# A change to a kernel

A Trainium2 kernel in Tile. Each change is traced through the code before it is run; then its result is given, and at the end why.

## The inputs

From the reference program:

~~~python
D_MODEL = 1024
BATCH = 1
SEQ = 512
DEPTH = 1
MEM_LEN = 256
EPS = 1e-6
SSD_INNER = 2 * D_MODEL
SSD_HEAD_DIM = 64
SSD_HEADS = SSD_INNER // SSD_HEAD_DIM
SSD_GROUPS = 4
SSD_HPG = SSD_HEADS // SSD_GROUPS
SSD_STATE = 128
SSD_CONV = 5
SSD_CHUNK = 128
SSD_XBC = SSD_INNER + 2 * SSD_GROUPS * SSD_STATE
ATTN_HEAD_DIM = 64
ATTN_Q_HEADS = D_MODEL // ATTN_HEAD_DIM
ATTN_KV_HEADS = 4
ATTN_GQA = ATTN_Q_HEADS // ATTN_KV_HEADS
ATTN_WIDTH = ATTN_Q_HEADS * ATTN_HEAD_DIM
ATTN_KV_WIDTH = ATTN_KV_HEADS * ATTN_HEAD_DIM
ATTN_WINDOW = 128
ATTN_BLOCK = 128
ROPE_THETA = 10000.0
XATTN_HEADS = 4
XATTN_HEAD_DIM = D_MODEL // XATTN_HEADS
FFN_HIDDEN = ((8 * D_MODEL + 3 * 256 - 1) // (3 * 256)) * 256
IN_SPLITS = (SSD_INNER, SSD_XBC, SSD_HEADS, SSD_HEADS, ATTN_WIDTH, ATTN_KV_WIDTH, ATTN_KV_WIDTH, 2 * D_MODEL)
IN_WIDTH = SSD_INNER + SSD_XBC + 2 * SSD_HEADS + ATTN_WIDTH + 2 * ATTN_KV_WIDTH + 2 * D_MODEL
D_MIX = D_MODEL
HGRN_W = D_MIX // 2
HGRN_HEADS = 4
def setup_inputs(seed=0):
    out = dict(first_inputs(seed))
    for name, value in second_inputs(seed + 1).items():
        if name != "x":
            out[name + "_2"] = value
    return out
def setup_inputs(seed=0):
    import zlib
    import numpy as np
    out = dict(_drawn_inputs(seed))
    spreads = {}
    factors = {'ssd_norm_g': 4.028,
     'attn_sink': 8.0,
     'norm_xattn_g': 8.0,
     'norm_mem_g': 8.0,
     'norm_ffn_g': 2.973,
     'ffn1_norm_2': 5.291,
     'mix_norm_2': 2.78,
     'lb_param_2': 8.0,
     'hgrn_out_norm_2': 8.0,
     'xattn_norm_2': 8.0,
     'mem_norm_2': 8.0,
     'ffn2_norm_2': 22.592,
     'final_norm_2': 8.077}
    for name, (base, spread) in spreads.items():
        noise = np.random.default_rng([zlib.crc32(name.encode()), seed]).standard_normal(out[name].shape)
        drawn = base * np.exp(spread * noise) if base else spread * noise
        out[name] = __import__('jax').numpy.asarray(drawn.astype(out[name].dtype))
    for name, factor in factors.items():
        out[name] = (out[name] * factor).astype(out[name].dtype)
    return out
~~~

## The kernel

This version passes the check below. Parts that the changes do not touch are left out, as marked.

~~~python
import numpy as np
import concourse.bass as bass
import concourse.tile as tile
from concourse import mybir
from concourse.alu_op_type import AluOpType as ALU
F = mybir.dt.float32
R = mybir.dt.float32r
I32 = mybir.dt.int32
AF = mybir.ActivationFunctionType
AX = mybir.AxisListType
P = 128
T = 512
D = 1024
KD = D // P
NC = T // P
EPS = 1e-6
FF = 2816
KF = FF // P
MEM = 256
NEG = -1.0e30
CB = 4
LOOKAHEAD = 3
RAW_BUFS = 4
SPLIT_BUFS = 4
A_BUFS = 82
N_CHUNKS = 0
O_Z, O_X, O_B, O_C, O_DTF, O_DTB, O_Q, O_K, O_V, O_G = (
    0, 2048, 4096, 4608, 5120, 5152, 5184, 6208, 6464, 6720)
def _cols(v, n):
    return np.ascontiguousarray(np.asarray(v).reshape(n, P).T)
def _rows(v):
    v = np.asarray(v).reshape(1, -1)
    return np.broadcast_to(v, (P, v.shape[1]))
def _dtrows(f, b):
    f, b = np.asarray(f).reshape(-1), np.asarray(b).reshape(-1)
    return np.concatenate([f, f, b, b]).reshape(P, 1)
VECS = [
# ... lines 38 to 57 left out
def _constants():
    i = np.arange(P)
    c = {}
    c["ident"] = np.eye(P)
    c["upper"] = (i[:, None] <= i[None]).astype(float)
    c["lower"] = (i[:, None] >= i[None]).astype(float)
    c["ones"] = np.ones((P, P))
    r_dir, r_g, r_h = i // 64, (i % 32) // 8, i % 8
    sel = np.zeros((P, 2, 4, 8))
    sel[i, r_dir, r_g, r_h] = 1
    c["csel"] = sel.reshape(P, 64)
    s = np.zeros((P, 2, 4, 2))
    s[i, r_dir, r_g, r_h // 4] = 1
    c["rsel"] = s.reshape(P, 16)
    dl = np.zeros((P, 4))
    dl[i, r_h % 4] = 1
    c["delta"] = dl
    c["maskf"] = np.where(i[None] < i[:, None], NEG, 0.0)
    c["maskb"] = np.where(i[None] > i[:, None], NEG, 0.0)
    j = np.arange(P)
    prev = np.where(j[None] >= i[:, None], 0.0, NEG)
    nxt = np.where(j[None] <= i[:, None], 0.0, NEG)
    c["maska"] = np.concatenate([prev, np.zeros((P, P)), nxt], 1)
    small = ["ident", "upper", "lower", "ones", "csel", "rsel", "delta", "maskf", "maskb", "maska"]
    cst = np.concatenate([c[n] for n in small], 1).astype(np.float32)
    off, o = {}, 0
    for n in small:
        off[n] = (o, c[n].shape[1])
        o += c[n].shape[1]
    half = 32
    inv = (np.float64(10000.0) ** (-np.arange(half, dtype=np.float64) / half)).astype(np.float32)
    ang = np.arange(T, dtype=np.float32)[None, :] * inv[:, None]
    cos, sin = np.cos(ang.astype(np.float64)), np.sin(ang.astype(np.float64))
    rot = np.concatenate([np.tile(cos, (4, 1)), np.concatenate([-sin, sin, -sin, sin], 0)], 1).astype(np.float32)
    lev = []
    for B in LEVELS:
        same = (i[:, None] // (2 * B)) == (i[None] // (2 * B))
        lev.append(same & ((i[:, None] // B) % 2 == 0) & ((i[None] // B) % 2 == 1))
    lev.append(np.eye(P) > 0)
    lev = np.concatenate(lev, 1).astype(np.int32)
    return cst, off, rot, lev
LEVELS = (64, 32, 16, 8, 4, 2, 1)
CST, CST_OFF, ROT, LEV = _constants()
NV = sum(n for _, n, _ in VECS)
def weave(*gens):
    live = [[g, float(max(c, 1)), 0.0] for g, c in gens]
    while live:
        e = min(live, key=lambda q: q[2] / q[1])
        try:
            e[2] += next(e[0]) or 0
        except StopIteration:
            live.remove(e)
def run(g):
    for _ in g:
        pass
class Kernel:
    def __init__(self, tc, ins, out, dbg=None, n_chunks=0):
        self.tc, self.nc, self.ins, self.out = tc, tc.nc, ins, out
        self.blocks, self.hi, self.lo = [], {}, {}
        self.loaded = 0
        self.n_chunks = n_chunks
        self.dbg = dbg
        self.uid = 0
    def nm(self, s):
        self.uid += 1
        return f"{s}_{self.uid}"
    def a(self, name="a", dt=F, n=T):
        return self.act.tile([P, n], dt, name=self.nm(name), tag="a", bufs=A_BUFS)
    def tiny(self, name, n, dt=F):
        return self.sm.tile([P, n], dt, name=self.nm(name), tag="tiny", bufs=48)
    def mm(self, n=T):
        return self.ps.tile([P, n], F, name=self.nm("mm"), tag="mm", bufs=4)
    def ax(self, n=T):
        return self.ps.tile([P, n], F, name=self.nm("ax"), tag="ax", bufs=4)
    def load_chunk(self):
        nc, c = self.nc, self.loaded
        self.loaded += 1
        if c >= self.n_chunks:
            return
        raw = self.wp.tile([P, CB * P], F, name=f"wr{c}", tag="wr", bufs=RAW_BUFS)
        hi = self.wp.tile([P, CB * P], R, name=f"wh{c}", tag="wh", bufs=SPLIT_BUFS)
        lo = self.wp.tile([P, CB * P], R, name=f"wl{c}", tag="wl", bufs=SPLIT_BUFS)
        nc.sync.dma_start(out=raw, in_=self.ins["weights"][c])
        nc.scalar.activation(hi, raw, AF.Copy)
        nc.vector.tensor_tensor(out=lo, in0=raw, in1=hi.bitcast(F), op=ALU.subtract)
        self.hi[c], self.lo[c] = hi, lo
    def wnext(self, specs):
        i, n = len(self.blocks), len(specs)
        c, b = divmod(i, CB)
        assert b + n <= CB
        self.blocks.extend(specs)
        while self.loaded <= c + LOOKAHEAD:
            self.load_chunk()
        s = slice(b * P, (b + n) * P)
        return self.hi[c][:, s], self.lo[c][:, s]
    def mm3(self, out, l, r, first, last):
        mm = self.nc.tensor.matmul
        (lh, ll), (rh, rl) = l, r
        mm(out, lhsT=lh, rhs=rh, start=first, stop=False)
        mm(out, lhsT=ll, rhs=rh, start=False, stop=False)
        mm(out, lhsT=lh, rhs=rl, start=False, stop=last)
    def proj(self, blks, acts, evac, groups=(4,), n=T):
        j, J, K = 0, len(blks), len(acts)
        groups = list(groups)
        while j < J:
            g = min(groups.pop(0) if groups else 1, J - j)
            pts = [self.mm() for _ in range(g)]
            for k in range(K):
                for i in range(g):
                    w = self.wnext([blks[j + i][k]])
                    self.mm3(pts[i][:, :n], w, [x[:, :n] for x in acts[k]], k == 0, k == K - 1)
                yield 3 * g * 213 * n // T
            for i in range(g):
                evac(j + i, pts[i][:, :n])
            j += g
    def proj_t(self, blks, acts, evac, toks):
        K, n = len(acts), len(blks[0]) * P
        pts = [self.mm() for _ in toks]
        for k in range(K):
            w = self.wnext(blks[k])
            for i, c in enumerate(toks):
                x = [v[:, c * P:(c + 1) * P] for v in acts[k]]
                self.mm3(pts[i][:, :n], x, w, k == 0, k == K - 1)
            yield 3 * len(toks) * 213 * n // T
        for i, c in enumerate(toks):
            evac(c, pts[i][:, :n])
    def split(self, x, scale=None, n=T):
        nc = self.nc
        hi, lo = self.a("hi", R), self.a("lo", R)
        hi, lo = hi[:, :n], lo[:, :n]
        if scale is None:
            nc.scalar.activation(hi, x, AF.Copy)
            nc.vector.tensor_tensor(out=lo, in0=x, in1=hi.bitcast(F), op=ALU.subtract)
        else:
            nc.scalar.activation(hi, x, AF.Copy, scale=scale)
            nc.vector.scalar_tensor_tensor(out=lo, in0=x, scalar=scale, in1=hi.bitcast(F),
                                           op0=ALU.mult, op1=ALU.subtract)
        return hi, lo
    def rsqrt(self, v, n):
        nc = self.nc
        r, t, b = self.tiny("r", n), self.tiny("t", n), self.tiny("b", n, I32)
        nc.vector.tensor_scalar(out=b, in0=v.bitcast(I32), scalar1=1, scalar2=None, op0=ALU.logical_shift_right)
        nc.vector.tensor_scalar(out=r.bitcast(I32), in0=b, scalar1=-1.0, scalar2=float(0x5F3759DF),
                                op0=ALU.mult, op1=ALU.add)
        for _ in range(4):
            nc.vector.tensor_tensor(out=t, in0=r, in1=r, op=ALU.mult)
            nc.vector.tensor_tensor(out=t, in0=t, in1=v, op=ALU.mult)
            nc.vector.tensor_scalar(out=t, in0=t, scalar1=-0.5, scalar2=1.5, op0=ALU.mult, op1=ALU.add)
            nc.vector.tensor_tensor(out=r, in0=r, in1=t, op=ALU.mult)
        return r
    class Norm:
        def __init__(self, k, gain, n=T):
            self.k, self.gain, self.n = k, k.vec(gain), n
            self.acts, self.acc = [], None
        def add(self, x):
            k, nc, m, n = self.k, self.k.nc, len(self.acts), self.n
            self.acts.append(k.split(x, self.gain[:, m:m + 1], n))
            sq = k.a("sq")[:, :n]
            nc.scalar.activation(sq, x, AF.Square)
            if self.acc is None:
                self.acc = sq
            else:
                nc.vector.tensor_tensor(out=self.acc, in0=self.acc, in1=sq, op=ALU.add)
        def finish(self, bcast=True):
            k, nc, n = self.k, self.k.nc, self.n
            c = n // P
            pt = k.ax()
            for i in range(c):
                nc.tensor.matmul(pt[:, i:i + 1], lhsT=self.acc[:, i * P:(i + 1) * P], rhs=k.ones[:, 0:1],
                                 start=True, stop=True)
            v = k.tiny("v", c)
            nc.vector.tensor_scalar(out=v, in0=pt[:, :c], scalar1=1.0 / D, scalar2=EPS, op0=ALU.mult, op1=ALU.add)
            r = k.rsqrt(v, c)
            rt = k.keep.tile([P, c], F, name=k.nm("rT"), tag="rT", bufs=4)
            nc.vector.tensor_copy(rt, r)
            rb = None
            if bcast:
                pb = k.ax()
                for i in range(c):
                    nc.tensor.matmul(pb[:, i * P:(i + 1) * P], lhsT=rt[:, i:i + 1].to_broadcast([P, P]),
                                     rhs=k.ident, start=True, stop=True)
                rb = k.a("rb")[:, :n]
                nc.scalar.activation(rb, pb[:, :n], AF.Copy)
            return rt, rb
    def vec(self, name):
        o = 0
        for n, w, _ in VECS:
            if n == name:
                return self.vecs[:, o:o + w]
            o += w
        raise KeyError(name)
    def tt(self, out, a, b, op):
        self.nc.vector.tensor_tensor(out=out, in0=a, in1=b, op=op)
    def build(self, stop=None):
        tc, nc = self.tc, self.nc
        with tc.tile_pool(name="keep", bufs=1) as self.keep, \
                tc.tile_pool(name="act", bufs=1) as self.act, \
                tc.tile_pool(name="wp", bufs=1) as self.wp, \
                tc.tile_pool(name="sm", bufs=1) as self.sm, \
                tc.tile_pool(name="ps", bufs=1, space=bass.MemoryType.PSUM) as self.ps:
            self.setup()
            for name in ("mixer1", "xattn1", "ffn1", "ffn2", "mixer2", "xattn2", "ffn3"):
                getattr(self, name)()
                if self.dbg is not None and name in self.dbg:
                    for m in range(KD):
                        nc.sync.dma_start(out=self.dbg[name][m * P:(m + 1) * P], in_=self.xs[m])
                if name == stop:
                    break
    def setup(self):
        nc = self.nc
        self.xs = []
        self.vecs = self.keep.tile([P, NV], F, name="vecs")
        nc.scalar.dma_start(out=self.vecs, in_=self.ins["vecs"])
        for m in range(KD):
            x = self.a("x")
            (nc.gpsimd if m % 2 else nc.scalar).dma_start(out=x, in_=self.ins["xt"][m * P:(m + 1) * P])
            self.xs.append(x)
        cst = self.keep.tile([P, CST.shape[1]], F, name="cst")
        nc.gpsimd.dma_start(out=cst, in_=self.ins["cst"])
        def c(n):
            o, w = CST_OFF[n]
            return cst[:, o:o + w]
        self.ident, self.upper, self.lower, self.ones = c("ident"), c("upper"), c("lower"), c("ones")
        self.delta = c("delta")
        o = CST_OFF["ident"][0]
        def rounded(n):
            w = CST_OFF[n][1]
            t = self.keep.tile([P, w], R, name=f"r_{n}")
            nc.gpsimd.tensor_copy(t, c(n))
            return t
        self.csel, self.rsel = rounded("csel"), rounded("rsel")
        self.maskf, self.maskb, self.maska = rounded("maskf"), rounded("maskb"), rounded("maska")
        self.ident_r = rounded("ident")
    def wb(self, name, k, c0):
        return [(name, k * P, c0, P, 0)]
    def mixer1(self):
        nc = self.nc
        norm = self.Norm(self, "norm_mix_g")
        for m in range(KD):
            norm.add(self.xs[m])
        self.h = norm.acts
        self.hn = norm
        self.rt = self.rb = None
        self.xs = None
        self.acc = [None] * KD
        run(self.step_sizes())
        run(self.group_inputs(0))
        for g in range(4):
            nxt = [self.group_inputs(g + 1)] if g < 3 else [self.qkv()]
            cost = 112 * 640 if g < 3 else 112 * 640
            if g > 0:
                nxt.append(self.branch_ssd(g - 1))
                cost += 32 * 640
            weave((self.chain(nxt), cost), (self.ssd(g), 33000))
        self.pm = [None] * KD
        weave((self.chain([self.gates_ssd(), self.branch_ssd(3), self.gates_attn(),
                           self.mem_kv("memt", "norm_mem_g", "w_xattn_kv")]), 224 * 640),
              (self.attention(), 80000))
        self.h = None
        run(self.branch_attn())
        self.mix_out()
    def chain(self, gens):
        for g in gens:
            yield from g
    def step_sizes(self):
        nc = self.nc
        blk = [[[("w_in", k * P, O_DTF, 32, 0), ("w_in", k * P, O_DTF, 32, 32),
                 ("w_in", k * P, O_DTB, 32, 64), ("w_in", k * P, O_DTB, 32, 96)] for k in range(KD)]]
        keep = {}
        def evac(j, pt):
            keep["pt"] = pt
        yield from self.proj(blk, self.h, evac, groups=(1,))
        self.rt, self.rb = self.hn.finish()
        pt = keep["pt"]
        bias, alog = self.vec("dt_bias"), self.vec("a_log")
        u, e, mx, t, z = self.a(), self.a(), self.a(), self.a(), self.a()
        self.tt(u, pt, self.rb, ALU.mult)
        nc.scalar.activation(e, u, AF.Abs, bias=bias)
        nc.scalar.activation(e, e, AF.Exp, scale=-1.0)
        nc.vector.tensor_scalar(out=mx, in0=u, scalar1=bias, scalar2=0.0, op0=ALU.add, op1=ALU.max)
        nc.vector.tensor_scalar(out=t, in0=e, scalar1=2.0, scalar2=None, op0=ALU.add)
        nc.vector.reciprocal(out=t, in_=t)
        self.tt(e, e, t, ALU.mult)
        self.tt(z, e, e, ALU.mult)
        nc.vector.tensor_scalar(out=t, in0=z, scalar1=1.0 / 15, scalar2=None, op0=ALU.mult)
        for d in (13, 11, 9, 7, 5, 3):
            nc.vector.scalar_tensor_tensor(out=t, in0=t, scalar=1.0 / d, in1=z, op0=ALU.add, op1=ALU.mult)
        nc.vector.scalar_tensor_tensor(out=t, in0=t, scalar=1.0, in1=e, op0=ALU.add, op1=ALU.mult)
        dt = self.a("dt")
        nc.vector.scalar_tensor_tensor(out=dt, in0=t, scalar=2.0, in1=mx, op0=ALU.mult, op1=ALU.add)
        ea = self.tiny("ea", 1)
        nc.scalar.activation(ea, alog, AF.Exp)
        da = self.a("da")
        nc.vector.tensor_scalar(out=da, in0=dt, scalar1=ea, scalar2=-1.0, op0=ALU.mult, op1=ALU.mult)
        lnd = self.a("lnd")
        nc.vector.tensor_scalar(out=lnd, in0=dt, scalar1=1e-37, scalar2=None, op0=ALU.max)
        nc.scalar.activation(lnd, lnd, AF.Ln)
        pa = self.ax()
        for c in range(NC):
            s = slice(c * P, (c + 1) * P)
            nc.tensor.transpose(pa[:, s], da[:, s], self.ident)
        at = self.a("aT")
        nc.scalar.activation(at, pa, AF.Copy)
        pd = self.ax()
        for c in range(NC):
# ... lines 363 to 372 left out
        H, G = self.a("H", R), self.a("G", R)
# ... lines 374 to 390 left out
        for c in range(NC):
            for lo, tri in ((0, self.upper), (64, self.lower)):
                s = slice(c * P + lo, c * P + lo + 64)
                nc.tensor.matmul(pct[:, s], lhsT=tri, rhs=at[:, s], start=True, stop=True)
        cT = self.a("cT")
        nc.scalar.activation(cT, pct, AF.Copy)
        self.ef = self.a("ef")
        nc.scalar.activation(self.ef, cT, AF.Exp)
        ptot = self.ax()
        nc.tensor.matmul(ptot, lhsT=self.ones, rhs=at, start=True, stop=True)
        self.dec = self.a("dec")
        nc.scalar.activation(self.dec, ptot, AF.Exp)
        self.tt(cT, ptot, cT, ALU.subtract)
        nc.scalar.activation(cT, cT, AF.Exp)
        self.tt(self.wdt, self.wdt, cT, ALU.mult)
    def conv5(self, tile_, pt):
        nc = self.nc
        w, b = self.vec("conv_w"), self.vec("conv_b")
        u, o = self.a("u"), self.a("cv")
        self.tt(u, pt, self.rb, ALU.mult)
        def wt(j):
            return w[:, j * 24 + tile_:j * 24 + tile_ + 1]
        nc.vector.tensor_scalar(out=o, in0=u, scalar1=wt(2), scalar2=b[:, tile_:tile_ + 1], op0=ALU.mult, op1=ALU.add)
        for j in (0, 1, 3, 4):
            d = j - 2
            dst = slice(max(0, -d), T - max(0, d))
            src = slice(max(0, d), T - max(0, -d))
            nc.vector.scalar_tensor_tensor(out=o[:, dst], in0=u[:, src], scalar=wt(j), in1=o[:, dst],
                                           op0=ALU.mult, op1=ALU.add)
        th = self.a("th")
        nc.scalar.activation(th, o, AF.Tanh, scale=0.5)
        y = self.a("cvo")
        nc.vector.scalar_tensor_tensor(out=y, in0=th, scalar=1.0, in1=o, op0=ALU.add, op1=ALU.mult)
        return y
    def transposed(self, x, scale, eng="act"):
        nc = self.nc
        pt = self.ax()
        for c in range(NC):
            s = slice(c * P, (c + 1) * P)
            nc.tensor.transpose(pt[:, s], x[:, s], self.ident)
        y = self.a("tr")
        nc.scalar.activation(y, pt, AF.Copy, scale=scale)
        return y
    def group_inputs(self, g):
        nc = self.nc
        if not hasattr(self, "gi"):
            self.gi = {}
        st = self.gi[g] = {}
        xt = [self.a("XT") for _ in range(NC)]
        st["X"] = xt
        blks = [[self.wb("w_in", k, o + g * P) for k in range(KD)] for o in (O_B, O_C)] + \
               [[self.wb("w_in", k, O_X + g * 512 + j * P) for k in range(KD)] for j in range(4)]
        def evac(j, pt):
            if j == 0:
                st["Bf"] = self.conv5(16 + g, pt)
                st["BT"] = self.transposed(st["Bf"], 0.25)
            elif j == 1:
                st["C"] = self.conv5(20 + g, pt)
                pcb = self.ax()
                for c in range(NC):
                    s = slice(c * P, (c + 1) * P)
                    nc.tensor.matmul(pcb[:, s], lhsT=st["Bf"][:, s], rhs=st["C"][:, s], start=True, stop=True)
                st["CB"] = self.a("CB")
                nc.scalar.activation(st["CB"], pcb, AF.Copy, scale=0.25)
                st["Bf"] = None
            else:
                m = j - 2
                y = self.conv5(g * 4 + m, pt)
                px = self.ax()
                for c in range(NC):
                    s = slice(c * P, (c + 1) * P)
                    nc.tensor.transpose(px[:, s], y[:, s], self.ident)
                for c in range(NC):
                    nc.scalar.activation(xt[c][:, m * P:(m + 1) * P], px[:, c * P:(c + 1) * P], AF.Copy, scale=0.5)
        yield from self.proj(blks, self.h, evac, groups=(4,) if g == 0 else ())
        zs = st["Z"] = [None] * NC
        zb = [[self.wb("w_in", k, O_Z + g * 512 + j * P) for j in range(4)] for k in range(KD)]
        if not hasattr(self, "rth"):
            self.rth = self.keep.tile([P, NC], F, name="rth")
            nc.vector.tensor_scalar(out=self.rth, in0=self.rt, scalar1=0.5, scalar2=None, op0=ALU.mult)
        def evz(c, pt):
            zs[c] = self.silu2_t(pt, self.rt[:, c:c + 1], self.rth[:, c:c + 1])
        yield from self.proj_t(zb, self.h, evz, range(NC))
    def silu2_t(self, pt, r, rh):
        nc = self.nc
        z, th = self.a("z"), self.a("th")
        nc.scalar.activation(z, pt, AF.Copy, scale=r)
        nc.scalar.activation(th, pt, AF.Tanh, scale=rh)
        nc.vector.scalar_tensor_tensor(out=z, in0=th, scalar=1.0, in1=z, op0=ALU.add, op1=ALU.mult)
        return z
    def hb(self, t, c, d, g):
        o = c * P + d * 64 + g * 8
        return t[:, o:o + 8].unsqueeze(2).to_broadcast([P, 8, 64])
    @staticmethod
    def v8(t):
        return t.rearrange("p (h q) -> p h q", h=8)
    def ssd(self, g):
# ... lines 488 to 491 left out
        for d, order in ((0, (0, 1, 2)), (1, (3, 2, 1))):
            prev = None
            for c in order:
                w = self.a("W")
                self.tt(self.v8(w), self.v8(X[c]), self.hb(self.wdt, c, d, g), ALU.mult)
                pt = self.ax()
                nc.tensor.matmul(pt, lhsT=BT[:, c * P:(c + 1) * P], rhs=w, start=True, stop=True)
                h = self.a("Hs")
                if prev is None:
# ... lines 501 to 509 left out
        for c in range(NC):
            s = slice(c * P, (c + 1) * P)
            py = self.ax()
            for half in range(2):
                E = []
# ... lines 515 to 556 left out
        for c in range(NC):
            nc.vector.tensor_scalar(out=v[c], in0=v[c], scalar1=r[:, c:c + 1], scalar2=None, op0=ALU.mult)
        if not hasattr(self, "ys"):
            self.ys = {}
        ys = self.ys[g] = []
        gain = self.vec("ssd_norm_g")
        for m in range(4):
            pt = self.ax()
            for c in range(NC):
                nc.tensor.transpose(pt[:, c * P:(c + 1) * P], v[c][:, m * P:(m + 1) * P], self.ident)
            ys.append(self.split(pt, gain[:, g * 4 + m:g * 4 + m + 1]))
            yield 430
    def branch_ssd(self, g):
        nc = self.nc
        blks = [[self.wb("w_branch_ssd", g * 4 + k, j * P) for k in range(4)] for j in range(KD)]
        def evac(j, pt):
            if g == 0:
                self.acc[j] = self.a("acc")
                nc.scalar.activation(self.acc[j], pt, AF.Copy)
            else:
                self.tt(self.acc[j], self.acc[j], pt, ALU.add)
                if g == 3:
                    nc.vector.scalar_tensor_tensor(out=self.acc[j], in0=self.gs[j], scalar=1.0, in1=self.acc[j],
                                                   op0=ALU.add, op1=ALU.mult)
        yield from self.proj(blks, self.ys.pop(g), evac, groups=())
    def gate(self, o, into):
        def evac(j, pt):
            t = self.a("gate")
            self.tt(t, pt, self.rb, ALU.mult)
            self.nc.scalar.activation(t, t, AF.Tanh, scale=0.5)
            into.append(t)
        blks = [[self.wb("w_in", k, o + j * P) for k in range(KD)] for j in range(KD)]
        yield from self.proj(blks, self.h, evac, groups=())
    def gates_ssd(self):
        self.gs = []
        yield from self.gate(O_G, self.gs)
    def gates_attn(self):
        self.ga = []
        yield from self.gate(O_G + D, self.ga)
    def qkv(self):
        nc = self.nc
        V = self.V = [self.a("V") for _ in range(2)]
        vb = [[self.wb("w_in", k, O_V + j * P) for j in range(2)] for k in range(KD)]
        def evv(c, pt):
            nc.scalar.activation(V[c // 2][:, (c % 2) * 256:(c % 2) * 256 + 256], pt, AF.Copy, scale=self.rt[:, c:c + 1])
        yield from self.proj_t(vb, self.h, evv, range(NC))
        cosr, sinr = self.a("cos"), self.a("sin")
        nc.gpsimd.dma_start(out=cosr, in_=self.ins["rot"][:, 0:T])
        nc.gpsimd.dma_start(out=sinr, in_=self.ins["rot"][:, T:2 * T])
        self.tt(cosr, cosr, self.rb, ALU.mult)
        self.tt(sinr, sinr, self.rb, ALU.mult)
        self.q, self.kd = [], []
        def evac(j, pt):
            u, us, o = self.a("u"), self.a("us"), self.a("rot")
            nc.scalar.activation(u, pt, AF.Copy)
            for b in range(4):
                nc.gpsimd.dma_start(out=us[b * 32:(b + 1) * 32], in_=u[(b ^ 1) * 32:(b ^ 1) * 32 + 32])
            self.tt(o, u, cosr, ALU.mult)
            self.tt(us, us, sinr, ALU.mult)
            self.tt(o, o, us, ALU.add)
            if j < 2:
                for i in range(2):
                    kd = self.a("kd")
                    for e in range(2):
                        nc.gpsimd.dma_start(out=kd[e * 64:(e + 1) * 64], in_=o[i * 64:(i + 1) * 64])
                    self.kd.append(kd)
            else:
                self.q.append(o)
        blks = [[self.wb("w_in", k, o + j * P) for k in range(KD)] for o, n in ((O_K, 2), (O_Q, 8)) for j in range(n)]
        yield from self.proj(blks, self.h, evac, groups=())
    def attention(self):
        nc = self.nc
        sink = self.vec("attn_sink")
        self.at = []
        for kv in range(4):
            hi = [self.a("ath", R) for _ in range(2)]
            lo = [self.a("atl", R) for _ in range(2)]
            for n in range(NC):
# ... lines 635 to 639 left out
                for pair in range(2):
                    qt = self.q[kv * 2 + pair]
                    S = []
# ... lines 643 to 675 left out
                for b in range(b0, b1):
# ... lines 677 to 679 left out
                    T_ = self.a("PT")
# ... lines 681 to 693 left out
    def branch_attn(self):
        nc = self.nc
        blks = [[self.wb("w_branch_attn", k, j * P) for k in range(KD)] for j in range(KD)]
        self.mixed = []
        def evac(j, pt):
            t = self.a("mx")
            nc.vector.scalar_tensor_tensor(out=t, in0=self.ga[j], scalar=1.0, in1=pt, op0=ALU.add, op1=ALU.mult)
            self.tt(t, t, self.acc[j], ALU.add)
            self.mixed.append(self.split(t, 0.5))
        yield from self.proj(blks, self.at, evac)
        self.at = self.q = self.kd = self.V = self.ga = self.gs = self.acc = None
    def residual(self, norm, half=False):
        nc, old = self.nc, self.xs
        new = []
        def evac(j, pt):
            x = self.a("x")
            if half:
                nc.vector.scalar_tensor_tensor(out=x, in0=pt, scalar=0.5, in1=old[j], op0=ALU.mult, op1=ALU.add)
            else:
                self.tt(x, pt, old[j], ALU.add)
            new.append(x)
            if norm is not None:
                norm.add(x)
        return evac, new
    def mix_out(self):
        self.xs = []
        for m in range(KD):
            x = self.a("x")
            self.nc.gpsimd.dma_start(out=x, in_=self.ins["xt"][m * P:(m + 1) * P])
            self.xs.append(x)
        self.norm = self.Norm(self, "norm_xattn_g")
        evac, new = self.residual(self.norm)
        blks = [[self.wb("w_mix_out", k, j * P) for k in range(KD)] for j in range(KD)]
        run(self.proj(blks, self.mixed, evac))
        self.xs, self.mixed = new, None
    def mem_kv(self, name, gain, wname):
        nc = self.nc
        norm = self.Norm(self, gain, n=MEM)
        for m in range(KD):
            x = self.a("mem")[:, :MEM]
            nc.gpsimd.dma_start(out=x, in_=self.ins[name][m * P:(m + 1) * P])
            norm.add(x)
        rt, rb = norm.finish()
        km = []
        def evk(j, pt):
            if j % 2 == 0:
                km.append(self.a("km"))
            self.tt(km[-1][:, (j % 2) * MEM:(j % 2) * MEM + MEM], pt, rb, ALU.mult)
        blks = [[self.wb(wname, k, j * P) for k in range(KD)] for j in range(KD)]
        yield from self.proj(blks, norm.acts, evk, n=MEM)
        vm = []
        for h in range(2):
            vb = [[self.wb(wname, k, D + h * 512 + j * P) for j in range(4)] for k in range(KD)]
            def evv(c, pt):
                v = self.a("vm")
                nc.scalar.activation(v, pt, AF.Copy, scale=rt[:, c:c + 1])
                vm.append(v)
            yield from self.proj_t(vb, norm.acts, evv, range(2))
        self.kvm = km, vm
    def xattn(self, wq, wo, norm_next):
        nc = self.nc
        rt, _ = self.norm.finish(bcast=False)
        h = self.norm.acts
        km, vm = self.kvm
        self.norm = self.kvm = None
        sc = self.keep.tile([P, NC], F, name=self.nm("sc"), tag="sc", bufs=2)
        nc.vector.tensor_scalar(out=sc, in0=rt, scalar1=1.0 / 16, scalar2=None, op0=ALU.mult)
        q = {}
        def evq(j, pt):
            q[j] = self.a("q")
            nc.scalar.activation(q[j], pt, AF.Copy)
        blks = [[self.wb(wq, k, j * P) for k in range(KD)] for j in range(KD)]
        gq = self.proj(blks, h, evq)
# ... lines 767 to 791 left out
        acts = []
# ... lines 793 to 818 left out
        self.norm = norm_next
# ... lines 820 to 823 left out
        self.xs = new
    def xattn1(self):
        self.xattn("w_xattn_q", "w_xattn_out", self.Norm(self, "norm_ffn_g"))
    def xattn2(self):
        self.xattn("w_q_mem_2", "w_o_mem_2", self.Norm(self, "ffn2_norm_2"))
    def ffn_up(self, gate, up):
        nc = self.nc
        _, rb = self.norm.finish()
        h = self.norm.acts
        self.norm = None
# ... lines 834 to 839 left out
        def evac(j, pt):
            i, kind, e = j // 4, (j % 4) // 2, j % 2
            t = self.a("g")
            self.tt(t, pt, rb, ALU.mult)
            if kind == 0:
                nc.scalar.activation(t, t, AF.Silu)
                g_[e] = t
            else:
                self.tt(t, t, g_.pop(e), ALU.mult)
                hs.append(self.split(t))
        run(self.proj(blks, h, evac))
        return hs
    def ffn_down(self, hs, down, norm_next, half):
        self.norm = norm_next
        evac, new = self.residual(norm_next, half)
        blks = [[self.wb(down, k, j * P) for k in range(KF)] for j in range(KD)]
        run(self.proj(blks, hs, evac, groups=()))
        self.xs = new
    def ffn1(self):
        hs = self.ffn_up(("w_ffn_in", 0), ("w_ffn_in", FF))
        self.ffn_down(hs, "w_ffn_out", self.NormNorm(self, "norm_final_g", "ffn1_norm_2"), False)
    def ffn2(self):
        hs = self.ffn_up(("ffn1_gate_2", 0), ("ffn1_up_2", 0))
        self.ffn_down(hs, "ffn1_down_2", self.Norm(self, "mix_norm_2"), True)
    class NormNorm(Norm):
        def __init__(self, k, g1, g2):
            super().__init__(k, g1)
            self.g1 = self.gain
            self.gain = k.keep.tile([P, KD], F, name="g12")
            k.tt(self.gain, self.g1, k.vec(g2), ALU.mult)
            self.acc2 = None
        def add(self, x):
            k, nc, m = self.k, self.k.nc, len(self.acts)
            super().add(x)
            sq = k.a("sq")
            nc.scalar.activation(sq, x, AF.Square, scale=self.g1[:, m:m + 1])
            if self.acc2 is None:
                self.acc2 = sq
            else:
                k.tt(self.acc2, self.acc2, sq, ALU.add)
        def finish(self):
            k, nc = self.k, self.k.nc
            pt = k.ax()
            for i in range(NC):
                for q, acc in enumerate((self.acc, self.acc2)):
                    nc.tensor.matmul(pt[:, q * NC + i:q * NC + i + 1], lhsT=acc[:, i * P:(i + 1) * P],
                                     rhs=k.ones[:, 0:1], start=True, stop=True)
            v1, v2 = k.tiny("v1", NC), k.tiny("v2", NC)
            nc.vector.tensor_scalar(out=v1, in0=pt[:, 0:NC], scalar1=1.0 / D, scalar2=EPS, op0=ALU.mult, op1=ALU.add)
            r1 = k.rsqrt(v1, NC)
            nc.vector.scalar_tensor_tensor(out=v2, in0=pt[:, NC:2 * NC], scalar=1.0 / D, in1=r1,
                                           op0=ALU.mult, op1=ALU.mult)
            k.tt(v2, v2, r1, ALU.mult)
            nc.vector.tensor_scalar(out=v2, in0=v2, scalar1=EPS, scalar2=None, op0=ALU.add)
            r2 = k.rsqrt(v2, NC)
            k.tt(r2, r2, r1, ALU.mult)
            rb = []
            for r in (r2, r1):
                pb = k.ax()
                for i in range(NC):
                    nc.tensor.matmul(pb[:, i * P:(i + 1) * P], lhsT=r[:, i:i + 1].to_broadcast([P, P]),
                                     rhs=k.ident, start=True, stop=True)
                t = k.a("rb")
                nc.scalar.activation(t, pb, AF.Copy)
                rb.append(t)
            new = []
            for m in range(KD):
                x = k.a("x")
                nc.vector.scalar_tensor_tensor(out=x, in0=k.xs[m], scalar=self.g1[:, m:m + 1], in1=rb[1],
                                               op0=ALU.mult, op1=ALU.mult)
                new.append(x)
            k.xs = new
            return None, rb[0]
# ... lines 913 to 929 left out
        def evac(h):
            def f(c, pt):
                x = xt[h, c]
                nc.vector.scalar_tensor_tensor(out=x, in0=pt, scalar=0.5, in1=x, op0=ALU.mult, op1=ALU.add)
                sq = self.a("sq")
                nc.scalar.activation(sq, x, AF.Square, accum_out=ss[c][h])
                if h == 1:
                    v = self.tiny("v", 1)
                    self.tt(v, ss[c][0], ss[c][1], ALU.add)
                    nc.vector.tensor_scalar(out=v, in0=v, scalar1=1.0 / D, scalar2=EPS, op0=ALU.mult, op1=ALU.add)
                    r = self.rsqrt(v, 1)
                    for e in range(2):
                        x = xt[e, c]
                        nc.vector.scalar_tensor_tensor(out=x, in0=x, scalar=r, in1=fg[e], op0=ALU.mult, op1=ALU.mult)
                        (nc.sync if e else nc.scalar).dma_start(out=self.out[c * P:(c + 1) * P, e * T:(e + 1) * T], in_=x)
            return f
# ... lines 946 to 948 left out
    def mixer2(self):
        nc = self.nc
        self.rt, self.rb = self.norm.finish()
        self.h = self.norm.acts
        self.norm = None
        self.rth = self.keep.tile([P, NC], F, name="rth2")
        nc.vector.tensor_scalar(out=self.rth, in0=self.rt, scalar1=0.5, scalar2=None, op0=ALU.mult)
        lev = self.keep.tile([P, LEV.shape[1]], I32, name="lev")
# ... lines 957 to 971 left out
        def evac(j, pt):
            u, th = self.a("u"), self.a("th")
            self.tt(u, pt, self.rb, ALU.mult)
            nc.scalar.activation(th, u, AF.Tanh, scale=0.5)
            if j < 4:
                nc.vector.tensor_scalar(out=th, in0=th, scalar1=hl[:, j:j + 1], scalar2=hc[:, j:j + 1],
                                        op0=ALU.mult, op1=ALU.add)
                kk = self.a("k")
                nc.vector.tensor_scalar(out=kk, in0=th, scalar1=-1.0, scalar2=1.0, op0=ALU.mult, op1=ALU.add)
                k.append(kk)
                lf.append(th)
                if j == 3:
                    for t in lf:
                        nc.scalar.activation(t, t, AF.Ln)
            else:
                nc.vector.scalar_tensor_tensor(out=u, in0=th, scalar=1.0, in1=u, op0=ALU.add, op1=ALU.mult)
                q.append(u)
# ... lines 989 to 992 left out
        def evv(c, pt):
            v = self.a("hv")
            nc.scalar.activation(v, pt, AF.Copy, scale=self.rt[:, c:c + 1])
            self.hv.append(v)
# ... lines 997 to 1004 left out
        acts = self.cv + self.yh
        self.norm = self.Norm(self, "xattn_norm_2")
# ... lines 1007 to 1010 left out
        self.xs = new
    def gate2(self):
        zb = [[self.wb("w_in_2", k, 1536 + j * P) for j in range(4)] for k in range(KD)]
        def evz(c, pt):
            self.hz.append(self.silu2_t(pt, self.rt[:, c:c + 1], self.rth[:, c:c + 1]))
        yield from self.proj_t(zb, self.h, evz, range(NC))
    def conv_branch(self):
# ... lines 1018 to 1022 left out
        def evac(j, pt):
            i, kind = divmod(j, 3)
            if kind == 0:
                cur["u"] = self.a("zc")
                nc.scalar.activation(cur["u"], pt, AF.Copy)
            elif kind == 1:
                m, o = cur.pop("u"), self.a("cv")
                self.tt(m, pt, m, ALU.mult)
                self.tt(m, m, rb2, ALU.mult)
                def wt(t):
                    return w[:, t * 4 + i:t * 4 + i + 1]
                nc.vector.tensor_scalar(out=o, in0=m, scalar1=wt(2), scalar2=None, op0=ALU.mult)
                for t, d in ((1, 1), (0, 2)):
                    nc.vector.scalar_tensor_tensor(out=o[:, d:], in0=m[:, :T - d], scalar=wt(t), in1=o[:, d:],
                                                   op0=ALU.mult, op1=ALU.add)
                cur["o"] = o
            else:
                o = cur.pop("o")
                self.tt(o, pt, o, ALU.mult)
                self.tt(o, o, self.rb, ALU.mult)
                self.cv.append(self.split(o))
        blks = [[self.wb("w_in_2", k, o + i * P) for k in range(KD)] for i in range(4) for o in (2560, 3072, 2048)]
        yield from self.proj(blks, self.h, evac, groups=())
    def hgrn(self, hd):
# ... lines 1047 to 1051 left out
        pb = self.ax()
# ... lines 1053 to 1063 left out
        nc.scalar.activation(kd, kd, AF.Exp, scale=-1.0)
# ... lines 1065 to 1067 left out
        S = self.a("S")
# ... lines 1069 to 1075 left out
        A = self.a("A")
        nc.gpsimd.memset(A, 0.0)
        A4 = A.rearrange("p (c t) -> p c t", c=NC)
        def level(i, l, r):
            pa = self.ax()
            for c in range(NC):
                nc.tensor.matmul(pa[:, cs[c]], lhsT=l[:, cs[c]], rhs=r[:, cs[c]], start=True, stop=True)
            nc.vector.copy_predicated(A4, self.lev[:, i * P:(i + 1) * P].unsqueeze(1).to_broadcast([P, NC, P]),
                                      pa.rearrange("p (c t) -> p c t", c=NC))
        for i, B in enumerate(LEVELS):
            def v(t):
                return t.rearrange("p (n t) -> p n t", t=2 * B)
# ... lines 1088 to 1105 left out
        o, sq = self.a("o"), self.a("sq")
# ... lines 1107 to 1114 left out
        pt = self.ax()
        for c in range(NC):
            nc.tensor.transpose(pt[:, cs[c]], o[:, cs[c]], self.ident)
        if hd == 0:
            self.hg = self.keep.tile([P, 4], F, name="hg")
# ... lines 1120 to 1123 left out
NV = sum(n for _, n, _ in VECS)
WEIGHTS = ["w_in", "w_branch_ssd", "w_branch_attn", "w_mix_out", "w_xattn_q", "w_xattn_kv", "w_xattn_out",
           "w_ffn_in", "w_ffn_out", "ffn1_gate_2", "ffn1_up_2", "ffn1_down_2", "w_in_2", "w_out_2", "w_q_mem_2",
           "w_kv_mem_2", "w_o_mem_2", "ffn2_gate_2", "ffn2_up_2", "ffn2_down_2"]
def pack(blocks, inputs):
    ws = {n: np.asarray(inputs[n])[0] for n in WEIGHTS}
    n = -(-len(blocks) // CB)
    out = np.zeros((n, P, CB, P), np.float32)
    for i, spec in enumerate(blocks):
        for name, r0, c0, w, d in spec:
            out[i // CB, :, i % CB, d:d + w] = ws[name][r0:r0 + P, c0:c0 + w]
    return out.reshape(n, P, CB * P)
def n_blocks():
    k1 = 8 + 6 * 8 * 4 + 8 * 4 * 4 + 2 * 8 + 10 * 8 + 128 + 128 + 64 + 64
    x = 64 + 128 + 64
    f = KF * 8 * 3
    return k1 + 2 * x + 3 * f + 28 * 8 + 64
N_CHUNKS = -(-n_blocks() // CB)
def host_arrays(blocks, inputs):
    a = {}
    a["weights"] = pack(blocks, inputs)
    a["vecs"] = np.ascontiguousarray(np.concatenate([f(inputs) for _, _, f in VECS], 1))
    a["cst"], a["rot"], a["lev"] = CST, ROT, LEV
    a["xt"] = np.ascontiguousarray(np.asarray(inputs["x"])[0].T)
    a["memt"] = np.ascontiguousarray(np.asarray(inputs["mem"])[0].T)
    a["memt_2"] = np.ascontiguousarray(np.asarray(inputs["mem_2"])[0].T)
    a["fgain"] = np.ascontiguousarray(_rows(inputs["final_norm_2"]))
    return a
SHAPES = {"weights": ((N_CHUNKS, P, CB * P), F), "vecs": ((P, NV), F), "cst": (CST.shape, F), "rot": (ROT.shape, F),
          "lev": (LEV.shape, I32), "xt": ((D, T), F), "memt": ((D, MEM), F), "memt_2": ((D, MEM), F),
          "fgain": ((P, D), F)}
def build(nc, stop=None, debug=()):
    ins = {n: nc.dram_tensor(n, s, d, kind="ExternalInput").ap() for n, (s, d) in SHAPES.items()}
    out = nc.dram_tensor("out", (T, D), F, kind="ExternalOutput").ap()
    dbg = {n: nc.dram_tensor("dbg_" + n, (D, T), F, kind="ExternalOutput").ap() for n in debug}
    with tile.TileContext(nc) as tc:
        k = Kernel(tc, ins, out, dbg, N_CHUNKS)
        k.build(stop)
    assert stop or len(k.blocks) == n_blocks(), (len(k.blocks), n_blocks())
    return k.blocks
def kernel(**inputs):
    import concourse.bacc as bacc
    from concourse.bass_utils import run_bass_kernel_spmd
    nc = bacc.Bacc("TRN2", target_bir_lowering=False, num_devices=1)
    blocks = build(nc)
    r = run_bass_kernel_spmd(nc, [host_arrays(blocks, inputs)], core_ids=[0])
    return np.asarray(r.results[0]["out"]).reshape(1, T, D)
~~~

## The check

Each version is built for the chip and then run in the instruction-level simulator with its race detector on. The run must end, and the outputs must be finite and agree with the reference within bounds. A version can fail by a data race, a semaphore race, a deadlock, NaN or inf, wrong values, a read of memory that it has not written, or a refusal by the build. The simulator fills memory that was never written with NaN and refuses most reads of bytes that still belong to an earlier tile. Tile gives a tile its slot at its first write; tiles of one tag take their slots in the order in which the code first writes them, while other ready work may be reordered; a deadlock over slots is found when the kernel is built.

## Change 1, to the kernel above

~~~diff
--- before.py
+++ after.py
@@ -219,26 +219,7 @@
             else:
                 nc.vector.tensor_tensor(out=self.acc, in0=self.acc, in1=sq, op=ALU.add)
         def finish(self, bcast=True):
-            k, nc, n = self.k, self.k.nc, self.n
-            c = n // P
-            pt = k.ax()
-            for i in range(c):
-                nc.tensor.matmul(pt[:, i:i + 1], lhsT=self.acc[:, i * P:(i + 1) * P], rhs=k.ones[:, 0:1],
-                                 start=True, stop=True)
-            v = k.tiny("v", c)
-            nc.vector.tensor_scalar(out=v, in0=pt[:, :c], scalar1=1.0 / D, scalar2=EPS, op0=ALU.mult, op1=ALU.add)
-            r = k.rsqrt(v, c)
-            rt = k.keep.tile([P, c], F, name=k.nm("rT"), tag="rT", bufs=4)
-            nc.vector.tensor_copy(rt, r)
-            rb = None
-            if bcast:
-                pb = k.ax()
-                for i in range(c):
-                    nc.tensor.matmul(pb[:, i * P:(i + 1) * P], lhsT=rt[:, i:i + 1].to_broadcast([P, P]),
-                                     rhs=k.ident, start=True, stop=True)
-                rb = k.a("rb")[:, :n]
-                nc.scalar.activation(rb, pb[:, :n], AF.Copy)
-            return rt, rb
+            return self.k.factor(self.acc, self.n, bcast)
     def vec(self, name):
         o = 0
         for n, w, _ in VECS:
@@ -292,15 +273,12 @@
         return [(name, k * P, c0, P, 0)]
     def mixer1(self):
         nc = self.nc
-        norm = self.Norm(self, "norm_mix_g")
-        for m in range(KD):
-            norm.add(self.xs[m])
-        self.h = norm.acts
-        self.hn = norm
-        self.rt = self.rb = None
+        self.acc = [None] * KD
+        kv = self.mem_kv("memt", "norm_mem_g", "w_xattn_kv")
+        next(kv)
+        self.normalized("norm_mix_g")
         self.xs = None
-        self.acc = [None] * KD
-        run(self.step_sizes())
+        weave((kv, 64 * 320), (self.step_sizes(), 12000))
         run(self.group_inputs(0))
         for g in range(4):
             nxt = [self.group_inputs(g + 1)] if g < 3 else [self.qkv()]
@@ -311,7 +289,7 @@
             weave((self.chain(nxt), cost), (self.ssd(g), 33000))
         self.pm = [None] * KD
         weave((self.chain([self.gates_ssd(), self.branch_ssd(3), self.gates_attn(),
-                           self.mem_kv("memt", "norm_mem_g", "w_xattn_kv")]), 224 * 640),
+                           ]), 160 * 640),
               (self.attention(), 80000))
         self.h = None
         run(self.branch_attn())
@@ -319,6 +297,41 @@
     def chain(self, gens):
         for g in gens:
             yield from g
+    def normalized(self, gain):
+        nc, xs, g = self.nc, self.xs, self.vec(gain)
+        acc = None
+        for x in xs:
+            sq = self.a("sq")
+            nc.scalar.activation(sq, x, AF.Square)
+            if acc is not None:
+                self.tt(sq, acc, sq, ALU.add)
+            acc = sq
+        _, rb = self.factor(acc)
+        self.h = []
+        for m, x in enumerate(xs):
+            t = self.a("h")
+            nc.vector.scalar_tensor_tensor(out=t, in0=x, scalar=g[:, m:m + 1], in1=rb, op0=ALU.mult, op1=ALU.mult)
+            self.h.append(self.split(t))
+    def factor(self, acc, n=T, bcast=True):
+        nc, c = self.nc, n // P
+        pt = self.ax()
+        for i in range(c):
+            nc.tensor.matmul(pt[:, i:i + 1], lhsT=acc[:, i * P:(i + 1) * P], rhs=self.ones[:, 0:1],
+                             start=True, stop=True)
+        v = self.tiny("v", c)
+        nc.vector.tensor_scalar(out=v, in0=pt[:, :c], scalar1=1.0 / D, scalar2=EPS, op0=ALU.mult, op1=ALU.add)
+        r = self.rsqrt(v, c)
+        rt = self.keep.tile([P, c], F, name=self.nm("rT"), tag="rT", bufs=4)
+        nc.vector.tensor_copy(rt, r)
+        rb = None
+        if bcast:
+            pb = self.ax()
+            for i in range(c):
+                nc.tensor.matmul(pb[:, i * P:(i + 1) * P], lhsT=rt[:, i:i + 1].to_broadcast([P, P]),
+                                 rhs=self.ident, start=True, stop=True)
+            rb = self.a("rb")[:, :n]
+            nc.scalar.activation(rb, pb[:, :n], AF.Copy)
+        return rt, rb
     def step_sizes(self):
         nc = self.nc
         blk = [[[("w_in", k * P, O_DTF, 32, 0), ("w_in", k * P, O_DTF, 32, 32),
@@ -327,11 +340,10 @@
         def evac(j, pt):
             keep["pt"] = pt
         yield from self.proj(blk, self.h, evac, groups=(1,))
-        self.rt, self.rb = self.hn.finish()
         pt = keep["pt"]
         bias, alog = self.vec("dt_bias"), self.vec("a_log")
         u, e, mx, t, z = self.a(), self.a(), self.a(), self.a(), self.a()
-        self.tt(u, pt, self.rb, ALU.mult)
+        nc.scalar.activation(u, pt, AF.Copy)
         nc.scalar.activation(e, u, AF.Abs, bias=bias)
         nc.scalar.activation(e, e, AF.Exp, scale=-1.0)
         nc.vector.tensor_scalar(out=mx, in0=u, scalar1=bias, scalar2=0.0, op0=ALU.add, op1=ALU.max)
@@ -407,10 +419,10 @@
         nc = self.nc
         w, b = self.vec("conv_w"), self.vec("conv_b")
         u, o = self.a("u"), self.a("cv")
-        self.tt(u, pt, self.rb, ALU.mult)
+        nc.scalar.activation(u, pt, AF.Copy)
         def wt(j):
             return w[:, j * 24 + tile_:j * 24 + tile_ + 1]
-        nc.vector.tensor_scalar(out=o, in0=u, scalar1=wt(2), scalar2=b[:, tile_:tile_ + 1], op0=ALU.mult, op1=ALU.add)
+        nc.scalar.activation(o, pt, AF.Identity, scale=wt(2), bias=b[:, tile_:tile_ + 1])
         for j in (0, 1, 3, 4):
             d = j - 2
             dst = slice(max(0, -d), T - max(0, d))
@@ -465,11 +477,8 @@
         yield from self.proj(blks, self.h, evac, groups=(4,) if g == 0 else ())
         zs = st["Z"] = [None] * NC
         zb = [[self.wb("w_in", k, O_Z + g * 512 + j * P) for j in range(4)] for k in range(KD)]
-        if not hasattr(self, "rth"):
-            self.rth = self.keep.tile([P, NC], F, name="rth")
-            nc.vector.tensor_scalar(out=self.rth, in0=self.rt, scalar1=0.5, scalar2=None, op0=ALU.mult)
         def evz(c, pt):
-            zs[c] = self.silu2_t(pt, self.rt[:, c:c + 1], self.rth[:, c:c + 1])
+            zs[c] = self.silu2_t(pt, 1.0, 0.5)
         yield from self.proj_t(zb, self.h, evz, range(NC))
     def silu2_t(self, pt, r, rh):
         nc = self.nc
@@ -582,8 +591,7 @@
     def gate(self, o, into):
         def evac(j, pt):
             t = self.a("gate")
-            self.tt(t, pt, self.rb, ALU.mult)
-            self.nc.scalar.activation(t, t, AF.Tanh, scale=0.5)
+            self.nc.scalar.activation(t, pt, AF.Tanh, scale=0.5)
             into.append(t)
         blks = [[self.wb("w_in", k, o + j * P) for k in range(KD)] for j in range(KD)]
         yield from self.proj(blks, self.h, evac, groups=())
@@ -598,13 +606,11 @@
         V = self.V = [self.a("V") for _ in range(2)]
         vb = [[self.wb("w_in", k, O_V + j * P) for j in range(2)] for k in range(KD)]
         def evv(c, pt):
-            nc.scalar.activation(V[c // 2][:, (c % 2) * 256:(c % 2) * 256 + 256], pt, AF.Copy, scale=self.rt[:, c:c + 1])
+            nc.scalar.activation(V[c // 2][:, (c % 2) * 256:(c % 2) * 256 + 256], pt, AF.Copy)
         yield from self.proj_t(vb, self.h, evv, range(NC))
         cosr, sinr = self.a("cos"), self.a("sin")
         nc.gpsimd.dma_start(out=cosr, in_=self.ins["rot"][:, 0:T])
         nc.gpsimd.dma_start(out=sinr, in_=self.ins["rot"][:, T:2 * T])
-        self.tt(cosr, cosr, self.rb, ALU.mult)
-        self.tt(sinr, sinr, self.rb, ALU.mult)
         self.q, self.kd = [], []
         def evac(j, pt):
             u, us, o = self.a("u"), self.a("us"), self.a("rot")
@@ -734,6 +740,7 @@
             nc.gpsimd.dma_start(out=x, in_=self.ins[name][m * P:(m + 1) * P])
             norm.add(x)
         rt, rb = norm.finish()
+        yield 0
         km = []
         def evk(j, pt):
             if j % 2 == 0:
~~~

### Trace

1. The hunks, in order.
 - `Norm.finish` delegates to a new `Kernel.factor`. It uses the same "ax", "tiny", "rT" and "a" tiles.
 - `mixer1` creates `mem_kv` first, advances it once, calls `normalized`, then weaves `(kv, 64 * 320)` with `(self.step_sizes(), 12000)`. Touched: tags "a", "mm" (4), "wr", "wh", "wl" (4 each), and the weight block order.
 - The attention weave loses `mem_kv`, and its cost becomes `160 * 640`.
 - `normalized` and `factor` are new. `self.h` becomes split, fully normalised x.
 - `step_sizes` loses `self.hn.finish()`, and u becomes a Copy of pt.
 - `conv5`: u is a Copy, and o an Identity activation from PSUM.
 - `group_inputs` drops `rth` and passes 1.0 and 0.5. `gate` and `qkv` drop `rb` and `rt`.
 - `mem_kv` gains `yield 0` after `norm.finish()`.

2. `factor`: the body matches the removed one with `k` replaced by `self`. `Norm.finish` passes `self.acc, self.n, bcast`, so for n=256 c=2 and the slices of acc stop at column 256. `NormNorm` has its own `finish`. Nothing in the arithmetic differs.

3. `normalized`: the first `sq` becomes acc. Each later trip writes `self.tt(sq, acc, sq, ALU.add)`, in place on the new tile, element for element. After 8 trips acc holds the sum of squares over the 8 tiles, and `factor(acc)` returns rb. Then t = x * g[m] * rb, and `split(t)` is called without a scale. Since rb scales by token (the free axis of t) and commutes with the contraction, every projection of `self.h` is already normalised. Dropping `rb` in conv5, gate and qkv, and `rt` in evv and evz, is algebraically consistent. In the rotary part, cos and sin lose rb while u already contains it.

4. New operands: `nc.scalar.activation(o, pt, AF.Identity, scale=wt(2), bias=b[...])` reads PSUM and takes [P,1] scale and bias. The Trainium skill's ScalarE page allows PSUM operands and per-partition pointers for both. conv5 reads pt twice, both on ScalarE, and writes SBUF. Legal.

5. Removed names: does anything in mixer1 still read `self.rt` or `self.rb`? The printed users in mixer1 were conv5, evz, gate, qkv and step_sizes, and all are edited. mixer2 sets both before use. The omitted lines of step_sizes and ssd cannot be checked.

6. Weight order: does the weave break `assert b + n <= CB`? step_sizes uses 8 single blocks and the key projection uses 64. Their sum, 72, is a multiple of 4. `proj_t` in mem_kv starts at 72 only if step_sizes finishes its blocks before it. Its eight yields total 8 * 639 = 5112, or 0.426 of 12000. kv passes 0.426 within its first group of eight yields (1278 each of 20480). So all 8 step blocks fall well before the `proj_t`. It uses 64 more, to 136. Group 0 then uses 48 singles, to 184, again a multiple of 4. The assertion holds.

7. "mm" slots in the weave: how many tiles are open together? `self.proj(blks, norm.acts, evk, n=MEM)` keeps the default `groups=(4,)`, so its first group opens four mm tiles, evacuated only after k = 7. step_sizes opens one with `groups=(1,)`. `mm` has `bufs=4`. At the start both progress values are 0, and `min` returns the first entry, kv. `next(kv)` had stopped at `yield 0`, before any mm write. So kv k=0 first-writes four mm tiles and fills the tag. The step_sizes tile is the fifth. Its first write, step k=0, needs one kv tile released, which needs `evac` after kv k=7. Waiting alone is no cycle, since kv's later matmuls may go ahead if ready. Whether they can become ready depends on the weights.

8. The block order, from progress steps 0.0624 (kv) and 0.05325 (step):
 - kv0: blocks 0-3
 - step0: 4; step1: 5
 - kv1: 6-9
 - step2: 10
 - kv2: 11-14
 - step3: 15
 - kv3: 16-19
 - step4: 20
 - kv4: 21-24
 - step5: 25
 - kv5: 26-29
 - step6: 30; step7: 31
 - kv6: 32-35
 - kv7: 36-39

 With CB = 4, the step blocks lie in chunk 1 (4, 5), chunk 2 (10), chunk 3 (15), chunk 5 (20), chunk 6 (25) and chunk 7 (30, 31).

9. "wh" and "wl" have `SPLIT_BUFS = 4`, with one tile per chunk, first written in chunk order. A tile is released after all its readers.
 - Chunks 0-3 take the four slots.
 - Chunk 0 has only kv0 readers, so it is released, and chunk 4 (16-19) takes its slot.
 - kv1 reads blocks 6-9 (chunks 1 and 2), kv2 reads 11-14 (chunks 2 and 3), and kv3 reads chunk 4. All run.
 - Chunks 1, 2 and 3 stay held, because steps 0-1, 2 and 3 have not run.
 - Chunk 4 is released after kv3, and chunk 5 takes that slot.
 - Chunk 5 holds block 20 for step4, which is also unable to run. Chunks 1, 2, 3 and 5 now occupy all four slots.
 - kv4 reads blocks 21-24. Block 24 is in chunk 6, which has no slot.

10. The cycle closes. kv4 waits for chunk 6. Chunk 6 waits for release of one of chunks 1, 2, 3 or 5. Those wait for step k=0 to 4, which write the fifth mm tile. That tile waits for the evacuation of a kv mm tile, which needs kv7, after kv4. Could a different scheduling order escape it? First writes within mm keep code order, so the four kv tiles come first. First writes within wh also keep code order. The matmuls write just these tiles, so reordering other ready work frees nothing.

11. Could the earlier code already sit in such a state? There `run(self.step_sizes())` stood alone, and mem_kv ran last in one chain, so one `proj` held mm at a time among the printed users. In the ssd weaves the printed generators that call `wnext` are in the chain only. The overlap of two projections is new.

12. Remaining: the memory keys and values now occupy 8 "a" tiles through the ssd groups. A total cannot be formed with ssd and attention partly left out, and the cycle is met before that. Values and operand legality gave nothing else.

13. Forecast: the slot cycle between the four "mm" tiles and the four "wh"/"wl" chunks occurs in the first weave of mixer1, on every schedule that keeps first-write order. It is found when the kernel is built, so a deadlock is expected ahead of any numerical comparison.

Verdict before the run: it deadlocks (chance of passing: 4 in 100).

### Result

The version deadlocked.

~~~text
DeadlockException: Deadlock detected!
Tile wh6_392 (needed by I-395, InstActivation from kernel.py::141) is waiting for a slot of tag 'wh' of pool 'wp' (bufs=4); all of that tag's slots are held by wh1_325, wh2_331, wh3_337, wh5_374.
Tile wr10_463 (needed by I-466, InstDMACopy from kernel.py::140) is waiting for a slot of tag 'wr' of pool 'wp' (bufs=4); all of that tag's slots are held by wr6_391, wr7_409, wr8_427, wr9_445.
Tile mm_93_354 (needed by I-361, InstMatmult from kernel.py::156) is waiting for a slot of tag 'mm' of pool 'ps' (bufs=4); all of that tag's slots are held by mm_89_314, mm_90_315, mm_91_316, mm_92_317.
If the tiles on a line above must be live at the same time, raise bufs= for their tag or give some of them another tag.
  line 1175, in kernel: blocks = build(nc)
  line 1166, in build: with tile.TileContext(nc) as tc:
~~~

## Trying a fix

Steps 7 to 10 found it: mm_93 waits on mm_89 to mm_92, and wh6 on wh1, wh2, wh3 and wh5. One cure: the woven key projection leaves `step_sizes` one of four "mm" slots; for that, only this call needs the narrower group.

~~~diff
--- before.py
+++ after.py
@@ -275,5 +275,5 @@
         nc = self.nc
         self.acc = [None] * KD
-        kv = self.mem_kv("memt", "norm_mem_g", "w_xattn_kv")
+        kv = self.mem_kv("memt", "norm_mem_g", "w_xattn_kv", groups=(3,))
         next(kv)
         self.normalized("norm_mix_g")
@@ -733,5 +733,5 @@
         run(self.proj(blks, self.mixed, evac))
         self.xs, self.mixed = new, None
-    def mem_kv(self, name, gain, wname):
+    def mem_kv(self, name, gain, wname, groups=(4,)):
         nc = self.nc
         norm = self.Norm(self, gain, n=MEM)
@@ -748,5 +748,5 @@
             self.tt(km[-1][:, (j % 2) * MEM:(j % 2) * MEM + MEM], pt, rb, ALU.mult)
         blks = [[self.wb(wname, k, j * P) for k in range(KD)] for j in range(KD)]
-        yield from self.proj(blks, norm.acts, evk, n=MEM)
+        yield from self.proj(blks, norm.acts, evk, groups=groups, n=MEM)
         vm = []
         for h in range(2):
~~~

Three key tiles and one step tile fill the four "mm" slots exactly, so each matmul can run in code order and release its chunk. The eight step blocks still precede the `proj_t`, which starts at block 72. The risk is tag "a": the memory keys and values hold eight of 82 slots through the ssd groups, whose lines are partly left out, so a second deadlock is possible. Chance of passing: 66 in 100.

The patched version passed the check.

The run confirms that the narrower first group ends the deadlock with the weave kept; the check met no second fault in tag "a" (the patched version was not run on a chip). It gives up one key tile in that first group, so the projection's remaining five come singly. "only this call needs the narrower group" was partly a guess, since the `memt_2` call is left out; the passing run shows the default enough there.

## Why change 1 failed

The deciding rule is Tile's: a slot is freed only after its tile's last use, read or write, and tiles of one tag take their slots in the order in which the code first writes them. The limits are in the code (`bufs=4` for "mm", `SPLIT_BUFS = 4`). Before the change, `run(self.step_sizes())` stood alone and `mem_kv` came later, last in its chain, so these two projections never held accumulators together.

On a chip. The build stops while the instructions are being ordered, so no program exists and nothing reaches a chip.

The trace in hindsight. The forecast of a deadlock was right. Steps 7 to 10 decided it, and they hold: recounting the costs, 1278 / 20480 = 0.0624 and 639 / 12000 = 0.05325, gives the listed block order.

The closing words of step 11, "The overlap of two projections is new", rest partly on left-out lines of `xattn` and `mixer2`, where generators such as `gq` are used unseen. Step 5 left unseen uses of `rt` and `rb` in `step_sizes` and `ssd` open. The failing build already settles that: the error is raised at the exit of `with tile.TileContext(nc) as tc:`, after the kernel had been traced, and a read of either attribute before `mixer2` sets it would have stopped the tracing first.

Step 12 left the "a" total open. The failing build did not settle it, but the patched version did: it keeps the memory keys and values through the ssd groups and passed with 82 slots.

To carry over. When two projection generators are newly woven, count the accumulator tiles both hold open against the tag's `bufs`, then lay out the shared weight blocks in issue order to see whether the waiting projection's unread chunks hold slots that the running one needs for its later chunks in order to finish.
